# A change to a kernel

A Trainium2 kernel in Tile. Each change is traced through the code before it is run; then its result is given, and at the end why.

## The inputs

From the reference program:

~~~python
D_MODEL = 1024
BATCH = 1
SEQ = 512
DEPTH = 4
N_MIXERS = 4
N_CONV_LAYERS = (DEPTH + 3) // 4
N_HGRN_LAYERS = (DEPTH + 2) // 4
N_MLSTM_LAYERS = (DEPTH + 1) // 4
N_SB_LAYERS = DEPTH // 4
D_FF = 2816
FFN_CONV = 3
CONV_WIDTH = 31
HGRN_EXPAND = 128
HGRN_HEADS = D_MODEL // HGRN_EXPAND
HGRN_FDIM = HGRN_HEADS * HGRN_EXPAND
HGRN_VDIM = D_MODEL // HGRN_HEADS
HGRN_CHUNK = 32
MLSTM_INNER = 2 * D_MODEL
MLSTM_HEADS = 4
MLSTM_HDIM = MLSTM_INNER // MLSTM_HEADS
MLSTM_CONV = 4
MLSTM_QKV_BLOCK = 4
MLSTM_CHUNK = 64
SB_HEADS = 16
SB_HDIM = D_MODEL // SB_HEADS
SB_BLOCK = 128
DN_ALPHA = (2.0 * DEPTH) ** 0.25
DN_BETA = (8.0 * DEPTH) ** -0.25
LN_EPS = 1e-5
RMS_EPS = 1e-6
kernel_name = 'hybrid_interleaved_conditioned_trunk'
~~~

The reference program's inputs, by name, type and shape:

~~~text
x: float32 [1, 512, 1024]
c: float32 [1, 1024]
ada_w: float32 [4, 1024, 6144]
ada_b: float32 [4, 6144]
post_ln_g: float32 [4, 2, 1024]
post_ln_b: float32 [4, 2, 1024]
ffn_w_up: float32 [4, 1024, 5632]
ffn_conv_w: float32 [4, 3, 5632]
ffn_conv_b: float32 [4, 5632]
ffn_w_down: float32 [4, 2816, 1024]
cc_w_pw1: float32 [1, 1024, 2048]
cc_b_pw1: float32 [1, 2048]
cc_dw_w: float32 [1, 31, 1024]
cc_dw_b: float32 [1, 1024]
cc_ln_g: float32 [1, 1024]
cc_ln_b: float32 [1, 1024]
cc_w_pw2: float32 [1, 1024, 1024]
cc_b_pw2: float32 [1, 1024]
hg_lb_logits: float32 [4, 1024]
hg_w_in: float32 [1, 1024, 4096]
hg_norm_g: float32 [1, 128]
hg_w_out: float32 [1, 1024, 1024]
ml_w_up: float32 [1, 1024, 4096]
ml_conv_w: float32 [1, 4, 2048]
ml_conv_b: float32 [1, 2048]
ml_w_q: float32 [1, 512, 4, 4]
ml_w_k: float32 [1, 512, 4, 4]
ml_w_v: float32 [1, 512, 4, 4]
ml_w_gates: float32 [1, 6144, 8]
ml_b_gates: float32 [1, 8]
ml_norm_g: float32 [1, 2048]
ml_skip: float32 [1, 2048]
ml_w_down: float32 [1, 2048, 1024]
sb_w_qkv: float32 [1, 1024, 3072]
sb_w_out: float32 [1, 1024, 1024]
~~~

## The kernel

This version passes the check below. Parts that the changes do not touch are left out, as marked.

~~~python
import math
from contextlib import ExitStack, contextmanager
import numpy as np
import concourse.bass as bass
import concourse.tile as tile
from concourse import mybir
from concourse._compat import with_exitstack
F32 = mybir.dt.float32
F32R = mybir.dt.float32r
AF = mybir.ActivationFunctionType
ALU = mybir.AluOpType
PSUM = bass.MemoryType.PSUM
P = 128
D = 1024
T = 512
KD = D // P
NT = T // P
DEPTH = 4
D_FF = 2816
NF = D_FF // P
ALPHA = (2.0 * DEPTH) ** 0.25
LN_EPS = 1e-5
RMS_EPS = 1e-6
I32 = mybir.dt.int32
CONV_W = 31
CONV_G = 7
CONV_PE = 4 * CONV_G
HC = 32
QKS = 6
STEPS = dict(q0=-1.69, k0=-0.87, z0=-0.6, z1=-0.39, s0=-0.19, w0=0.2, s1=0.3, w1=0.5, m0=1.13)
# ... lines 31 to 40 stand in the diff
CB = 4
FB = 4
WBUFS = 3
TAIL = 3
HEAD = 3
C_CONVW, C_CONVB, C_ADAB, C_PG, C_PB, C_MIX = 0, 132, 176, 224, 240, 256
def pack_up(w):
    k, n = w.shape
    return w.reshape(k // P, P, n // P, P).transpose(2, 1, 0, 3).reshape(n // P, P, (k // P) * P)
def pack_down(w):
    k, n = w.shape
    a = w.reshape(k // (2 * P), 2, P, n // T, T)
    return a.transpose(3, 0, 2, 1, 4).reshape((n // T) * (k // (2 * P)), P, 2 * T)
def cols(v):
    return v.reshape(-1, P).T
def pack(inp):
    a = {k: np.asarray(v) for k, v in inp.items()}
    o = {}
    o["x"] = a["x"].reshape(T, D)
    o["c"] = a["c"].reshape(1, D)
    o["ident"] = np.eye(P, dtype=np.float32)
    for i in range(DEPTH):
        o[f"ada{i}"] = a["ada_w"][i].T.reshape(48, P, D)
        mix = []
# ... lines 65 to 67 left out
        elif i == 1:
            mix = [cols(a["hg_lb_logits"].reshape(-1))]
        elif i == 2:
            mix = [cols(a["ml_conv_w"][0].reshape(-1)), cols(a["ml_conv_b"][0]), cols(a["ml_norm_g"][0]),
                   cols(a["ml_skip"][0])]
        par = np.concatenate(
            [cols(a["ffn_conv_w"][i].reshape(-1)), cols(a["ffn_conv_b"][i]), cols(a["ada_b"][i]),
             cols(a["post_ln_g"][i].reshape(-1)), cols(a["post_ln_b"][i].reshape(-1))] + mix, axis=1)
# ... lines 76 to 83 left out
    dw = np.zeros((CONV_PE, D), np.float32)
# ... lines 85 to 88 left out
    o["hqf"] = pack_up(w[:, :2 * D])
    o["hv"] = pack_down(w[:, 2 * D:3 * D])
    o["hg"] = pack_up(w[:, 3 * D:])
# ... lines 92 to 113 left out
    o["sqk"] = pack_up(w[:, :2 * D])
    o["sv"] = pack_down(w[:, 2 * D:])
# ... lines 116 to 120 left out
class Trunk:
    def __init__(self, ctx, tc, ins, out):
        self.ctx, self.tc, self.nc, self.ins, self.out = ctx, tc, tc.nc, ins, out
        nc = self.nc
        E = ctx.enter_context
        self.const = E(tc.tile_pool(name="const", bufs=1))
        self.wp = E(tc.tile_pool(name="wp", bufs=2))
        self.xp = E(tc.tile_pool(name="xp", bufs=1))
        self.sp = E(tc.tile_pool(name="sp", bufs=2))
        self.ps = E(tc.tile_pool(name="ps", bufs=1, space=PSUM))
# ... lines 131 to 139 left out
        self.sbc = self.const.tile([P, D], F32, name="sbc")
        cb = self.wp.tile([P, D], F32, tag="raw", bufs=3, name="cb")
        nc.sync.dma_start(out=cb, in_=ins["c"].broadcast_to([P, D]))
        nc.scalar.activation(out=self.sbc, in_=cb, func=AF.Silu)
        self.X = [self.xp.tile([P, D], F32, name=f"X{t}") for t in range(NT)]
        self.par = {}
# ... lines 146 to 152 left out
        self.late = 0
# ... lines 154 to 158 left out
    def begin_layer(self, i):
        nc = self.nc
        w = self.ins[f"par{i}"].shape[1]
        par = self.sp.tile([P, 368], F32, tag="par", name=f"par{i}")
        nc.sync.dma_start(out=par[:, :w], in_=self.ins[f"par{i}"])
        self.par[i] = par
        ab = self.sp.tile([P, 48], F32, tag="adab", name=f"adab{i}")
        nc.vector.tensor_copy(ab, par[:, C_ADAB:C_ADAB + 48])
        nc.vector.tensor_scalar(out=ab[:, 8:24], in0=ab[:, 8:24], scalar1=1.0, scalar2=None, op0=ALU.add)
        nc.vector.tensor_scalar(out=ab[:, 32:48], in0=ab[:, 32:48], scalar1=1.0, scalar2=None, op0=ALU.add)
# ... lines 169 to 174 left out
        for j in js:
            self.ada_q.append((i, j, ab, ac))
    def ada_unit(self, pool, bufs):
        nc = self.nc
        i, j, ab, ac = self.ada_q.pop(0)
        raw = pool.tile([P, D], F32, tag="araw", bufs=bufs, name=f"ada{i}_{j}")
        nc.sync.dma_start(out=raw, in_=self.ins[f"ada{i}"][j])
        nc.vector.tensor_tensor_reduce(out=raw, in0=raw, in1=self.sbc, scale=1.0, scalar=ab[:, j:j + 1],
                                       op0=ALU.mult, op1=ALU.add, accum_out=ac[:, j:j + 1])
    def fill(self, n=1):
        for _ in range(n):
            if self.apool is not None and self.ada_q:
# ... lines 187 to 189 left out
    def behind(self):
        with ExitStack() as es:
            for z in self.chain or ():
                es.enter_context(self.tc.issue_after(z.ins))
# ... lines 194 to 198 left out
    def unit(self, w, u, name, gate=None, rowc=None, pool=None, bufs=WBUFS, prio=WPRIO, into=None):
        nc = self.nc
        pool = pool or self.wp
        with self.tc.high_priority(offset=prio):
            raw = self.wp.tile([P, D], F32, tag="raw", bufs=3, name=f"r_{name}_{u}")
            nc.sync.dma_start(out=raw, in_=w[u])
            if gate is not None:
                r = raw.rearrange("p (a c) -> p a c", a=2)
                gr = gate.rearrange("p (a c) -> p a c", a=1).broadcast_to([P, 2, T])
                if rowc is None:
                    nc.vector.tensor_tensor(out=r, in0=r, in1=gr, op=ALU.mult)
                else:
                    nc.vector.scalar_tensor_tensor(out=r, in0=r, scalar=rowc, in1=gr, op0=ALU.mult, op1=ALU.mult)
            return self.parts(raw, f"{name}_{u}", pool, bufs, into)
    def parts(self, raw, name, pool=None, bufs=WBUFS, into=None):
        nc = self.nc
        pool = pool or self.wp
        tile_ = into or (lambda tag, nm: pool.tile([P, D], F32R, tag=tag, bufs=bufs, name=nm))
        hi = tile_("whi", f"wh_{name}")
# ... lines 218 to 221 left out
    def bank(self, name, tag="mm"):
        b = self.turn[tag].pop(0)
        self.turn[tag].append(b)
        return self.ps.tile([P, T], F32, tag=f"bank{b}", name=name)
    @contextmanager
    def together(self, *ready):
        traced = self.nc.cur_bb.bb.instructions
        n = len(traced)
        with self.tc.manual_schedule(engines={mybir.EngineType.PE}), self.tc.high_priority(offset=GPRIO):
# ... lines 231 to 237 left out
    def up_mm(self, ps, hl, c0, c1, ks=range(KD)):
# ... lines 239 to 244 left out
    def up_head(self, w, us, name):
        hl = {}
        for u in us:
            hl[u] = self.unit(w, u, name)
            self.pre[u] = self.bank(f"p_{name}_{u}")
# ... lines 250 to 252 left out
        self.late = 3
    def up(self, w, u, name, fills=1):
        if u in self.pre:
            ps = self.pre.pop(u)
        else:
            if self.late:
                self.late -= 1
                with self.behind():
                    hl = self.unit(w, u, name)
            else:
                hl = self.unit(w, u, name)
            ps = self.bank(f"p_{name}_{u}")
# ... lines 265 to 267 left out
    def ring(self, pool, src, name, keep=False, slots=None):
        nc = self.nc
        memo = {}
        def act(k, h):
            key = k if keep else (k, h)
            if key not in memo:
                with self.tc.high_priority(offset=WPRIO):
                    if slots:
                        ah, al = slots(k)
                    else:
                        ah = pool.tile([P, T], F32R, tag="ah", bufs=8, name=f"{name}h{k}_{h}")
                        al = pool.tile([P, T], F32R, tag="al", bufs=8, name=f"{name}l{k}_{h}")
# ... lines 280 to 284 left out
    def down(self, w, nk, act, name, halves, evict, head=0, tail=0, gate=None, rowc=None, early=0, turn=None, spare=None):
        npair = nk // 2
        def load(h, kp, into=None):
            return self.unit(w, h * npair + kp, name, None if gate is None else gate[:, h * T:(h + 1) * T], rowc, into=into)
        def mm(bank, h, t, kp, hl, first, last):
            for a in range(2):
# ... lines 291 to 293 left out
                for n, (l, r) in enumerate(((ah, wh), (al, wh), (ah, wl))):
                    self.nc.tensor.matmul(bank, l[:, ts_], r, start=(kp == first and a == n == 0),
                                          stop=(kp == last and a == 1 and n == 2))
        if early:
            hls = [load(0, kp) for kp in range(early)]
            for t0 in (0, 2):
                banks = [self.bank(f"pe_{name}_{t0 + t}") for t in range(2)]
                for kp in range(early):
                    for t in range(2):
                        mm(banks[t], 0, t0 + t, kp, hls[kp], 0, early - 1)
                for t in range(2):
                    evict(0, t0 + t, banks[t], True)
            self.psum(**turn)
        for h in range(halves):
            banks = [self.bank(f"p_{name}_{h}_{t}") for t in range(NT)]
            k0 = early if h == 0 else 0
            nh = head if h == 0 else 0
            nt = tail if h == halves - 1 else 0
            end = npair - 1
            hls = [load(h, kp) for kp in range(k0, nh)]
            for t0 in (0, 2):
                for kp in range(k0, nh):
                    for t in (t0, t0 + 1):
                        mm(banks[t], h, t, kp, hls[kp], k0, end)
            for kp in range(max(nh, k0), npair - nt):
                hl = load(h, kp)
                for t in range(NT):
                    mm(banks[t], h, t, kp, hl, k0, end)
            hls = [load(h, kp, spare if kp > npair - nt else None) for kp in range(npair - nt, npair)]
            for t in range(NT):
# ... lines 324 to 335 stand in the diff
                ts_ = slice(t * P, (t + 1) * P)
                wh, wl = (z[:, a * T:(a + 1) * T] for z in hl)
                for n, (l, r) in enumerate(((ah, wh), (al, wh), (ah, wl))):
                    self.nc.tensor.matmul(bank, l[:, ts_], r, start=(kp == first and a == n == 0),
                                          stop=(kp == last and a == 1 and n == 2))
        for h, kps in early:
            hls = [load(h, kp) for kp in kps]
            for t0 in (0, 2):
                banks = [self.bank(f"pe_{name}_{h}_{t0 + t}") for t in range(2)]
                for kp, hl in zip(kps, hls):
                    for t in range(2):
                        mm(banks[t], h, t0 + t, kp, hl, kps[0], kps[-1])
                    if kp == kps[-1]:
                        for t in range(2):
                            evict(h, t0 + t, banks[t], True)
                    yield
        banks = [self.bank(f"p_{name}_0_{t}") for t in range(NT)]
        for kp in bridge:
            hl = load(0, kp)
# ... lines 355 to 361 stand in the diff
                for kp, hl in zip(left[h], hls[h]):
                    mm(bank, h, t, kp, hl, left[h][0] if h else bridge[0], left[h][-1])
                evict(h, t, bank)
    def gate_rows(self, ep, i, which, tag="tr"):
        nc = self.nc
        gc = self.adac[i][:, (16 if which == 0 else 40):]
        gb = ep.tile([P, D], F32, name=f"gate{i}_{which}")
        if not (which == 1 and i):
            for q in range(2):
                dg = self.sp.tile([P, T], F32, tag="u", bufs=4, name=f"dg{i}_{which}_{q}")
                for j in range(4):
                    nc.vector.tensor_scalar(out=dg[:, j * P:(j + 1) * P], in0=self.ident,
                                            scalar1=gc[:, 4 * q + j:4 * q + j + 1], scalar2=None, op0=ALU.mult)
                ps = self.bank(f"gb{i}_{which}_{q}", tag)
                nc.tensor.matmul(ps, self.onesr.bitcast(F32), dg, start=True, stop=True)
                nc.scalar.copy(gb[:, q * T:(q + 1) * T], ps)
            return gb
        name = f"dg{i}_{which}"
        raw = self.wp.tile([P, D], F32, tag="raw", bufs=3, name=f"r_{name}")
# ... lines 381 to 384 left out
        for q in range(2):
            ps = self.bank(f"gb{i}_{which}_{q}", tag)
# ... lines 387 to 390 left out
    def post_rows(self, i, which, tile):
        nc = self.nc
        rows = []
        for n in ("png", "pnb"):
            r = tile(f"{n}{i}_{which}")
            nc.sync.dma_start(out=r, in_=self.ins[f"{n}{i}"][which:which + 1, :].broadcast_to([P, D]))
            rows.append(r)
        return rows
    def settle(self):
        nc = self.nc
        if self.due is None:
            return
        g, b = self.post_rows(*self.due, lambda n: self.wp.tile([P, D], F32, tag="raw", bufs=3, name=n))
        self.due = None
        for t in range(NT):
            nc.vector.tensor_tensor(out=self.X[t], in0=self.X[t], in1=g, op=ALU.mult)
            nc.vector.tensor_tensor(out=self.X[t], in0=self.X[t], in1=b, op=ALU.add)
    def mod_cols(self, i, which, prev):
# ... lines 409 to 411 left out
        sc = ac[:, (8 if which == 0 else 32):][:, :KD]
        if prev is None:
            return sc, sh
# ... lines 415 to 417 left out
        GB = self.sp.tile([P, 2 * KD], F32, tag="GB", name=f"GB{i}_{which}")
        nc.vector.tensor_tensor(out=GB[:, :KD], in0=g, in1=sc, op=ALU.mult)
        nc.vector.tensor_tensor(out=GB[:, KD:], in0=b, in1=sc, op=ALU.mult)
        nc.vector.tensor_tensor(out=GB[:, KD:], in0=GB[:, KD:], in1=sh, op=ALU.add)
        return GB[:, :KD], GB[:, KD:]
    def new_h(self, name):
        self.hh = self.xp.tile([P, KD, T], F32R, tag="hh", name=f"hh_{name}")
        self.hl = self.xp.tile([P, KD, T], F32R, tag="hl", name=f"hl_{name}")
    def make_h(self, n, t, G, B, name):
        nc = self.nc
        ts_ = slice(t * P, (t + 1) * P)
        for q in range(2):
            ps = self.trbank(f"tr_{name}_{t}_{q}")
# ... lines 431 to 433 left out
            hf = self.sp.tile([P, 4, P], F32, tag="u", bufs=4, name=f"hf_{name}_{t}_{q}")
            for j in range(4):
# ... lines 436 to 439 left out
                else:
                    nc.vector.tensor_scalar(out=hf[:, j, :], in0=ps[:, j * P:(j + 1) * P], scalar1=G[:, k:k + 1],
                                            scalar2=B[:, k:k + 1], op0=ALU.mult, op1=ALU.add)
# ... lines 443 to 446 left out
    def first_h(self, i, w=None, us=(), name=None):
        nc, tc = self.nc, self.tc
        G, B = self.mod_cols(i, 0, None)
        self.new_h("first")
        with tc.tile_pool(name="start", bufs=1, side="right", reuse_waits="tile") as st:
            hl = []
            for u in us:
                self.pre[u] = self.bank(f"p_{name}_{u}")
            for k in range(KD):
# ... lines 456 to 466 left out
                if k < len(us):
                    hl.append(self.unit(w, us[k], name, pool=st, bufs=len(us), prio=0))
                    self.up_mm(self.pre[us[k]], hl[k], 0, T, range(k + 1))
    def sub_end(self, ep, i, which, nxt, bias=None, gate=None, due=True):
        nc = self.nc
        name = f"{i}{which}"
        assert self.due is None or not due
        if gate is None:
            gate = self.gate_rows(ep, i, which)
        if nxt is None:
            pg, pb = self.post_rows(i, which, lambda n: ep.tile([P, D], F32, name=n))
# ... lines 478 to 480 left out
        if bias is not None:
            nc.vector.tensor_tensor(out=bias, in0=bias, in1=gate, op=ALU.mult)
            for t in range(NT):
                nc.vector.scalar_tensor_tensor(out=self.X[t], in0=self.X[t], scalar=ALPHA, in1=bias, op0=ALU.mult, op1=ALU.add)
            alpha = 1.0
        if nxt is not None:
            G, B = self.mod_cols(nxt[0], nxt[1], (i, which))
        st = {}
        begun = set()
        def evict(h, t, ps, partial=False):
            hs = slice(h * T, (h + 1) * T)
            a = 1.0 if (h, t) in begun else alpha
            if partial:
                begun.add((h, t))
                nc.vector.scalar_tensor_tensor(out=self.X[t][:, hs], in0=self.X[t][:, hs], scalar=a, in1=ps,
                                               op0=ALU.mult, op1=ALU.add)
                return
            if h == 0:
                st[t] = self.sp.tile([P, 2, 6], F32, tag="st", bufs=4, name=f"st_{name}_{t}")
            X = self.X[t]
            nc.vector.scalar_tensor_tensor(out=X[:, hs], in0=X[:, hs], scalar=a, in1=ps, op0=ALU.mult, op1=ALU.add)
# ... lines 502 to 505 left out
            if nxt is None:
                for q in range(2):
# ... lines 508 to 510 left out
                    nc.vector.scalar_tensor_tensor(out=X[:, hs], in0=X[:, hs], scalar=mv[:, 2:3], in1=pb[:, hs],
                                                   op0=ALU.mult, op1=ALU.add)
# ... lines 513 to 518 left out
        return gate, evict
    def rstd(self, st, name):
# ... lines 521 to 523 left out
        nc.vector.tensor_scalar(out=mv[:, 1:2], in0=mv[:, 1:2], scalar1=LN_EPS, scalar2=None, op0=ALU.add)
# ... lines 525 to 528 left out
    def normalise(self, o, x, mv, split=True):
        nc = self.nc
        for q in range(2):
            hs = slice(q * T, (q + 1) * T)
            if q == 0 and split:
                nc.vector.tensor_scalar(out=o[:, hs], in0=x[:, hs], scalar1=mv[:, 2:3], scalar2=mv[:, 3:4],
                                        op0=ALU.mult, op1=ALU.add)
            else:
                nc.scalar.activation(out=o[:, hs], in_=x[:, hs], func=AF.Identity, scale=mv[:, 2:3], bias=mv[:, 3:4])
    def conformer(self, nxt):
# ... lines 539 to 547 left out
        with tc.tile_pool(name="cf", bufs=1, reuse_waits="tile") as op, ExitStack() as es, \
                tc.tile_pool(name="cd", bufs=1, space=bass.MemoryType.DRAM) as dr:
            par = op.tile([P, 288], F32, name="cpar")
            nc.sync.dma_start(out=par, in_=ins["cpar"])
            tm = op.tile([P, NT, D], F32, name="tm")
            st = [op.tile([P, KD, 6], F32, name=f"cst{t}") for t in range(NT)]
            cf = es.enter_context(tc.tile_pool(name="cg", bufs=1, reuse_waits="tile"))
# ... lines 555 to 568 left out
            for j in range(KD):
# ... lines 570 to 575 left out
                nc.vector.scalar_tensor_tensor(out=u[:, pad:pad + T], in0=pa, scalar=bp1(j), in1=sg, op0=ALU.add, op1=ALU.mult)
# ... lines 577 to 593 left out
                nc.vector.tensor_scalar(out=o, in0=u[:, :T], scalar1=dww(0, j), scalar2=dwb(j), op0=ALU.mult, op1=ALU.add)
                for tap in range(1, nd):
                    nc.vector.scalar_tensor_tensor(out=o, in0=u[:, tap:tap + T], scalar=dww(tap, j), in1=o,
                                                   op0=ALU.mult, op1=ALU.add)
                nc.vector.tensor_tensor(out=o, in0=pc, in1=o, op=ALU.add)
# ... lines 599 to 601 left out
            es.close()
            cf = es.enter_context(tc.tile_pool(name="ch", bufs=1, reuse_waits="tile"))
# ... lines 604 to 608 left out
            for j in range(KD):
# ... lines 610 to 614 left out
                us.append(v)
            bias = cf.tile([P, D], F32, name="bpw2")
            nc.sync.dma_start(out=bias, in_=ins["bpw2"].broadcast_to([P, D]))
            gate, evict = self.sub_end(cf, i, 0, nxt, bias)
            act = self.ring(cf, us, "cu", keep=True)
            self.down(ins["pw2"], KD, act, "pw2", 2, evict, tail=TAIL, gate=gate,
                      spare=lambda tag, nm: cf.tile([P, D], F32R, tag="tw", bufs=4, name=nm))
    def hgrn(self, nxt):
# ... lines 623 to 625 left out
        par = self.par[i]
        with tc.tile_pool(name="hg", bufs=1, reuse_waits="tile") as op, ExitStack() as es:
            og = [op.tile([P, T], F32, name=f"og{k}") for k in range(H)]
            ng = op.tile([P, 1], F32, name="hng")
            nc.sync.dma_start(out=ng, in_=ins["hng"])
            vs = es.enter_context(ExitStack())
            vp = vs.enter_context(tc.tile_pool(name="hv", bufs=1, side="right", reuse_waits="tile"))
            hp = es.enter_context(tc.tile_pool(name="hh", bufs=1, reuse_waits="tile"))
            rst = hp.tile([P, T], F32, name="rst")
# ... lines 635 to 640 left out
            lb = hp.tile([P, 8, H], F32, name="lb")
            mx, sm = lb[:, 4, :], lb[:, 5, :]
# ... lines 643 to 648 left out
            nc.vector.tensor_tensor(out=sm, in0=lb[:, 0, :], in1=lb[:, 1, :], op=ALU.add)
            for l in range(2, DEPTH):
                nc.vector.tensor_tensor(out=sm, in0=sm, in1=lb[:, l, :], op=ALU.add)
            nc.vector.reciprocal(out=sm, in_=sm)
            for l in range(i + 1):
                nc.vector.tensor_tensor(out=lb[:, l, :], in0=lb[:, l, :], in1=sm, op=ALU.mult)
            cum = lb[:, 6, :]
            nc.vector.tensor_copy(cum, lb[:, 0, :])
            for l in range(1, i + 1):
                nc.vector.tensor_tensor(out=cum, in0=cum, in1=lb[:, l, :], op=ALU.add)
            nc.vector.tensor_tensor(out=cum, in0=cum, in1=lb[:, 0, :], op=ALU.subtract)
            oml = lb[:, 7, :]
            nc.vector.tensor_scalar(out=oml, in0=cum, scalar1=-1.0, scalar2=1.0, op0=ALU.mult, op1=ALU.add)
            v = [[vp.tile([P, T], F32, tag="va", bufs=8, name=f"hv{t}_{h}") for h in range(2)] for t in range(NT)]
            def put_v(h, t, ps):
# ... lines 664 to 669 stand in the diff
            NC = T // HC
            c3 = lambda ap: ap.rearrange("p (n c) -> p n c", c=HC)
            at = lambda ap, x: c3(ap)[:, :, x:x + 1]
            bc = lambda ap: ap.broadcast_to([P, NC, HC])
            pj, SG, run = {}, {}, {}
            def project_q(hd):
                pq = self.up(ins["hqf"], hd, "hqf", fills=0)
                E, Q = wt("E", hd, 1), wt("Q", hd, QB)
                nc.scalar.activation(out=E, in_=pq, func=AF.Sigmoid)
                nc.vector.tensor_tensor(out=Q, in0=pq, in1=E, op=ALU.mult)
                pj[hd] = Q,
            def project_f(hd):
                pf = self.up(ins["hqf"], H + hd, "hqf", fills=0)
                F, K, G = wt("F", hd, QB), wt("K", hd, QB), wt("G", hd, QB)
                nc.scalar.activation(out=F, in_=pf, func=AF.Sigmoid)
# ... lines 685 to 688 left out
                pj[hd] += F, K, G
            def open_gate(hd):
                pg = self.up(ins["hg"], hd, "hg", fills=0)
                SG[hd] = vp.tile([P, T], F32, tag="SG", bufs=3, name=f"SG{hd}")
# ... lines 693 to 695 left out
            def decay(hd, Q, F, K, G):
                nc.scalar.activation(out=F, in_=F, func=AF.Ln)
                nc.scalar.activation(out=G, in_=G, func=AF.Ln)
                nc.vector.tensor_tensor(out=F, in0=F, in1=G, op=ALU.add)
                B = wt("B", hd, 1)
                nc.vector.tensor_tensor_scan(out=B, data0=rst, data1=F, initial=0.0, op0=ALU.mult, op1=ALU.add)
                ex = hp.tile([P, 3, NC], F32, tag="ex", bufs=2, name=f"ex{hd}")
                fl = lambda z: ex[:, z, :].rearrange("p (n c) -> p n c", c=1)
                bl, br = at(B, HC - 1), at(B, HC // 2 - 1)
                nc.vector.tensor_tensor(out=fl(2), in0=bl, in1=br, op=ALU.subtract)
                nc.vector.tensor_copy(fl(0), br)
                nc.vector.tensor_copy(fl(1), bl)
                nc.scalar.activation(out=ex, in_=ex, func=AF.Exp)
                QP, KP, QD, KD_ = wt("QP", hd), wt("KP", hd), wt("QD", hd), wt("KD", hd)
                nc.vector.tensor_tensor(out=c3(G), in0=c3(B), in1=bc(br), op=ALU.subtract)
                nc.scalar.activation(out=B, in_=G, func=AF.Exp)
                nc.vector.tensor_tensor(out=QP, in0=Q, in1=B, op=ALU.mult)
                nc.scalar.activation(out=F, in_=G, func=AF.Exp, scale=-1.0)
                nc.vector.tensor_tensor(out=KP, in0=K, in1=F, op=ALU.mult)
                nc.vector.tensor_tensor(out=c3(KD_), in0=c3(KP), in1=bc(fl(2)), op=ALU.mult)
                nc.vector.tensor_tensor(out=c3(QD), in0=c3(QP), in1=bc(fl(0)), op=ALU.mult)
                return QP, KP, QD, KD_, ex[:, 1, :]
            def mix(hd, stag, QP, KP, QD, KD_, dec):
                pk = self.bank(f"hkz{hd}", "sc")
# ... lines 720 to 726 left out
                    bs = slice(b * P, (b + 1) * P)
                    nc.tensor.matmul(pS[:, bs], KP[:, bs], QP[:, bs], start=True, stop=True)
                sT = wt("sT", hd)
                nc.vector.tensor_tensor(
                    out=sT.bitcast(I32).rearrange("p (b t) -> p b t", b=NT),
                    in0=pS.bitcast(I32).rearrange("p (b t) -> p b t", b=NT),
                    in1=msk.rearrange("p (b t) -> p b t", b=1).broadcast_to([P, NT, P]), op=ALU.bitwise_and)
                vh = [v[b][hd // 4][:, (hd % 4) * P:(hd % 4 + 1) * P] for b in range(NT)]
                yield
                pv = [self.bank(f"hkv{hd}_{r}", "kv") for r in range(4)]
                for b in range(NT):
                    bs = slice(b * P, (b + 1) * P)
                    for r in range(4):
                        if 4 * b + r < NC - 1:
                            rs = slice(32 * r, 32 * r + 32)
# ... lines 742 to 752 stand in the diff
                    bs = slice(b * P, (b + 1) * P)
                    nc.tensor.matmul(po[:, bs], sT[:, bs], vh[b], start=(b == 0), stop=False)
                yield
                for n in range(NC):
                    b, r = divmod(n, 4)
                    nc.tensor.matmul(po[32 * r:32 * r + 32, b * P:(b + 1) * P], QD[:, n * HC:(n + 1) * HC], Ss[n],
                                     start=False, stop=(b == NT - 1), tile_position=(0, 32 * r))
                sq = wt("sT", f"sq{hd}")
                nc.scalar.activation(out=sq, in_=po, func=AF.Square)
                ms = hp.tile([P, 8], F32, tag="ms", bufs=2, name=f"ms{hd}")
                nc.vector.tensor_reduce(out=ms[:, 0:4], in_=sq.rearrange("p (b d) -> p b d", b=NT),
                                        axis=mybir.AxisListType.X, op=ALU.add)
                nc.vector.tensor_scalar(out=ms[:, 0:4], in0=ms[:, 0:4], scalar1=1.0 / P, scalar2=RMS_EPS,
                                        op0=ALU.mult, op1=ALU.add)
                nc.gpsimd.tensor_tensor(out=ms[:, 4:8], in0=ms[:, 0:4], in1=self.mhalf[:, 0:4], op=ALU.pow)
                ob = wt("ob", hd, 1)
                for b in range(NT):
                    nc.scalar.mul(ob[:, b * P:(b + 1) * P], po[:, b * P:(b + 1) * P], ms[:, 4 + b:5 + b])
                yield
                pt = self.bank(f"hot{hd}", "sc")
                for b in range(NT):
                    nc.tensor.transpose(pt[:, b * P:(b + 1) * P], ob[:, b * P:(b + 1) * P], self.ident)
                nc.vector.tensor_tensor(out=og[hd], in0=pt, in1=SG[hd], op=ALU.mult)
                yield
            def decays(pr, act):
                if act is not None:
# ... lines 779 to 792 stand in the diff
                a, b = 2 * pr, 2 * pr + 1
                end = pr == H // 2 - 1
                us = [(project_q, a), (project_f, a), (open_gate, a), (project_q, b), (project_f, b), (open_gate, b)]
                if end:
                    us = us[:2] + us[3:5] + [us[2], us[5]]
                for z, (fn, hd) in enumerate(us):
                    todo.append((6 * pr + z, lambda fn=fn, hd=hd: last.update(x=fn(hd))))
                d = 6 * pr + (4 if end else 6)
                todo.append((d - 0.1, lambda pr=pr, end=end: decays(pr, None if end else last["x"])))
                for hd, ts_ in ((a, HA_END if end else HA), (b, HB_END if end else HB)):
                    for z, t in enumerate(ts_):
                        todo.append((d + t + 0.001 * z, lambda hd=hd: next(run[hd])))
            for z in range(6):
                todo.append((6 * H // 2 + z / 2, lambda: next(dn)))
            todo.sort(key=lambda x: x[0])
            with tc.manual_schedule(engines={mybir.EngineType.PE}):
                for _, fn in todo:
# ... lines 810 to 815 stand in the diff
    def mlstm(self, nxt):
        nc, tc, ins = self.nc, self.tc, self.ins
        i = 2
        H, DH, NM = 4, 512, 16
        par = self.par[i]
        cw = lambda tap, m: par[:, C_MIX + tap * NM + m:C_MIX + tap * NM + m + 1]
        cb, ngc, skc = ((lambda m, o=o: par[:, C_MIX + o + m:C_MIX + o + m + 1]) for o in (64, 80, 96))
        offs = [0, 512, 896, 1152]
        with tc.tile_pool(name="mx", bufs=1, reuse_waits="tile") as mp, \
                tc.tile_pool(name="md", bufs=1, space=bass.MemoryType.DRAM) as dr:
            xc = [mp.tile([P, T], F32, name=f"xc{m}") for m in range(NM)]
            with tc.tile_pool(name="ma", bufs=1, reuse_waits="tile") as ap:
                vd = [dr.tile([2, P, D], F32, name=f"mvd{h}") for h in range(H)]
                Sr = [ap.tile([P, 1280], F32, name=f"Sr{h}") for h in range(H)]
                self.psum(mm="012", at="34", sm="5", tr="67")
# ... lines 831 to 843 left out
                pG = self.bank("mgates", "sm")
# ... lines 845 to 849 left out
                def scores(hd, ys):
                    for sb in range(NT):
                        n = T - sb * P
                        ps = self.bank(f"ms{hd}_{sb}", "at")
# ... lines 854 to 863 left out
                gate = self.gate_rows(mp, i, 0)
                for hd in range(H):
# ... lines 866 to 869 left out
                    for q in range(4):
# ... lines 871 to 875 left out
                        if m == 3:
                            self.turn["at"].append(2)
                        nc.scalar.activation(out=o, in_=px, func=AF.Identity, scale=cw(3, m), bias=cb(m))
                        for s in (1, 2, 3):
                            nc.vector.scalar_tensor_tensor(out=o[:, s:], in0=px[:, :T - s], scalar=cw(3 - s, m),
                                                           in1=o[:, s:], op0=ALU.mult, op1=ALU.add)
# ... lines 882 to 898 left out
                        if q % 2 == 0:
                            ys.append([ap.tile([P, w], F32R, tag=n, bufs=2, name=f"{n}{m}")
                                       for n, w in (("whi", D), ("wlo", D), ("ph", 1280), ("pl", 1280))])
                        xh, xl, yh, yl = (z[:, q % 2 * T:(q % 2 + 1) * T] for z in ys[-1])
                        wh, wl = (z[:, D + q % 2 * P:D + (q % 2 + 1) * P] for z in ys[-1][2:])
# ... lines 904 to 915 left out
                        vs = ap.tile([P, T], F32, tag="y", bufs=4, name=f"mvs{m}")
                        nc.scalar.copy(vs, ps)
                        for u in range(2):
                            nc.sync.dma_start(out=vd[hd][u].rearrange("p (b c) -> p b c", b=2)[:, :, q * P:(q + 1) * P],
                                              in_=vs[:, 2 * u * P:2 * (u + 1) * P].rearrange("p (b c) -> p b c", b=2))
# ... lines 921 to 928 left out
                    if hd == 1:
                        self.settle()
                gs = self.sp.tile([P, T], F32, tag="u", bufs=4, name="gs")
                nc.scalar.copy(gs, pG)
                u4 = lambda nm: self.sp.tile([P, T], F32, tag="u", bufs=4, name=nm)[0:4, :]
                gi, gf, ga = u4("gi"), u4("gf"), u4("ga")
                gb = ap.tile([P, 32 + 4 * P], F32, tag="bd", bufs=1, name="gb")[0:4, 0:T]
                for z, dst in ((0, gi), (1, gf)):
                    ps = self.trbank(f"mg{z}")
                    nc.tensor.matmul(ps[0:4, :], msel[:, 4 * z:4 * z + 4], gs, start=True, stop=True)
                    nc.vector.tensor_scalar(out=dst, in0=ps[0:4, :], scalar1=bg[:, z:z + 1], scalar2=None, op0=ALU.add)
# ... lines 940 to 944 left out
                nc.vector.tensor_tensor_scan(out=ga, data0=on4, data1=gf, initial=0.0, op0=ALU.mult, op1=ALU.add)
                nc.vector.tensor_tensor(out=gi, in0=gi, in1=ga, op=ALU.subtract)
                nc.vector.tensor_tensor_scan(out=gb, data0=on4, data1=gi, initial=0.0, op0=ALU.mult, op1=ALU.max)
                nc.vector.tensor_tensor(out=ga, in0=ga, in1=gb, op=ALU.add)
# ... lines 949 to 957 left out
                self.turn["at"].append(5)
                scores(H - 1, ys)
                for hd in range(H):
# ... lines 961 to 963 left out
                    for sb in range(NT):
                        n = T - sb * P
                        e = self.sp.tile([P, T], F32, tag="u", bufs=4, name=f"me{hd}_{sb}")
                        nc.vector.tensor_scalar(out=e[:, :n], in0=pM[:, sb * P:], scalar1=cols_[:, 0, sb, hd:hd + 1],
                                                scalar2=0.0, op0=ALU.add, op1=ALU.min)
# ... lines 969 to 975 left out
                    for sb in range(NT):
                        for z in (ph, pl):
                            nc.tensor.matmul(pd[:, sb * P:], self.onesr, z[:, offs[sb]:offs[sb] + T - sb * P],
                                             start=(sb == 0 and z is ph), stop=(sb == NT - 1 and z is pl))
                    rc = ap.tile([P, 4, NT], F32, tag="rc", bufs=2, name=f"rc{hd}")
                    ju = self.sp.tile([P, T], F32, tag="u", bufs=4, name=f"ju{hd}")[:, 0:P]
                    for t in range(NT):
                        nc.vector.tensor_tensor_reduce(out=ju, in0=pd[:, t * P:(t + 1) * P], in1=self.ident, scale=1.0, scalar=0.0,
                                                       op0=ALU.mult, op1=ALU.add, accum_out=rc[:, 2, t:t + 1])
# ... lines 985 to 987 left out
                    vu = [self.unit(vd[hd], u, f"mv{hd}", pool=ap, bufs=2) for u in range(2)]
                    hn = [ap.tile([P, DH], F32, tag="y", bufs=4, name=f"hn{hd}_{t}") for t in range(NT)]
                    for t in range(NT):
                        pn = self.bank(f"mn{hd}_{t}", "at")
# ... lines 992 to 996 left out
                        st = self.sp.tile([P, 2, 6], F32, tag="st", bufs=4, name=f"mst{hd}_{t}")
                        mv = self.sp.tile([P, 4], F32, tag="mv", bufs=4, name=f"mmv{hd}_{t}")
# ... lines 999 to 1002 left out
                        nc.vector.tensor_scalar(out=mv[:, 1:2], in0=mv[:, 1:2], scalar1=LN_EPS, scalar2=None, op0=ALU.add)
# ... lines 1004 to 1008 left out
                    for q in range(4):
# ... lines 1010 to 1014 left out
                        nc.vector.scalar_tensor_tensor(out=xc[m], in0=pt, scalar=ngc(m), in1=xc[m], op0=ALU.mult, op1=ALU.add)
# ... lines 1016 to 1020 left out
            with tc.tile_pool(name="mb", bufs=1, reuse_waits="tile") as bp:
                self.psum(mm="012345", tr="67")
                gate, evict = self.sub_end(bp, i, 0, nxt, gate=gate)
                self.down(ins["mdn"], NM, self.ring(bp, xc, "mu"), "mdn", 2, evict, tail=TAIL, gate=gate,
                          spare=lambda tag, nm: bp.tile([P, D], F32R, tag="tw", bufs=4, name=nm))
    def stick(self, nxt):
# ... lines 1027 to 1030 left out
        with tc.tile_pool(name="so", bufs=1, reuse_waits="tile") as op, ExitStack() as es:
            so = []
            kp = es.enter_context(tc.tile_pool(name="sk", bufs=1, reuse_waits="tile"))
            v = [kp.tile([P, D], F32, name=f"sv{t}") for t in range(NT)]
            last = []
            def put_v(h, t, ps):
                last.append(nc.scalar.copy(v[t][:, h * T:(h + 1) * T], ps))
            hid = lambda k, h: (self.hh[:, k, :], self.hl[:, k, :])
            self.down(ins["sv"], KD, hid, "sv", 2, put_v, head=HEAD)
            self.settle()
# ... lines 1041 to 1051 left out
            with tc.issue_after(last[-1].ins):
                nc.scalar.preload_act_table_set("natural_log_exp_and_others")
            gate = self.gate_rows(op, i, 0, "mm")
            free = [(kp, f"n{j}") for j in range(QKS)] + [(op, f"o{j}") for j in range(2 * KD)]
            def slot(name, keep=False):
                s = next(f for f in free if not keep or f[0] is op)
# ... lines 1058 to 1061 left out
            def drop(name):
                s = z_slot.pop(name)
                free.insert(sum(f[0] is kp for f in free) if s[0] is kp else len(free), s)
# ... lines 1065 to 1091 left out
            def scores(p, hh, qs, ks, kx):
                zt = kp.tile([P, 1280], F32, tag="zt", bufs=ZTB, name=f"zt{p}{hh}")
                for g, (s0, s1) in enumerate(seg):
                    zb = self.bank(f"z{g}_{p}{hh}", "z")
                    for sb in range(NT):
                        lo, hi = max(s0, offs[sb]), min(s1, offs[sb] + T - sb * P)
                        if lo < hi:
                            t0 = sb * P + lo - offs[sb]
                            for kk in (ks, kx):
                                nc.tensor.matmul(zb[:, lo - s0:hi - s0], kk[hh][:, sb * P:(sb + 1) * P],
                                                 qs[hh][:, t0:t0 + hi - lo], start=(kk is ks), stop=(kk is kx))
# ... lines 1103 to 1106 left out
            def softplus(p, hh, zt):
# ... lines 1108 to 1113 left out
                nc.vector.scalar_tensor_tensor(out=sp_, in0=zt, scalar=0.0, in1=sp_, op0=ALU.max, op1=ALU.add)
# ... lines 1115 to 1119 left out
            def weigh(p, hh, zt, sh, sl):
                cb = [self.bank(f"c{g}_{p}{hh}", "c") for g in range(3)]
                ct = [cb[0], cb[1][:, 0:384], cb[2][:, 0:256], cb[1][:, 384:512]]
                for sb in ORD:
                    n = T - sb * P
                    for sc in range(sb, NT):
                        o = (sc - sb) * P
                        for part in (sh, sl):
                            nc.tensor.matmul(ct[sb][:, o:n], negu if sc == sb else negone,
                                             part[:, offs[sc]:offs[sc] + T - sc * P],
                                             start=(sc == sb and part is sh), stop=(sc == NT - 1 and part is sl))
                    g = (0, None, 2, 1)[sb]
                    if g is not None:
                        s_ = slice(*seg[g])
                        nc.vector.tensor_tensor(out=zt[:, s_], in0=cb[g][:, :seg[g][1] - seg[g][0]], in1=zt[:, s_],
                                                op=ALU.add)
# ... lines 1136 to 1139 left out
            def mix(p, av):
                po = self.bank(f"so{p}", "z")
                for sb in range(NT):
                    n = T - sb * P
                    for hh in range(2):
                        c = (2 * p + hh) * HD
                        nc.tensor.matmul(po[HD * hh:HD * hh + HD, sb * P:], v[sb][:, c:c + HD], av[hh][:, offs[sb]:offs[sb] + n],
                                         start=(sb == 0), stop=(sb == NT - 1), tile_position=(0, HD * hh))
                so.append([slot(f"so{z}{p}", True) for z in "hl"])
                nc.scalar.copy(so[p][0], po)
                nc.vector.tensor_tensor(out=so[p][1], in0=po, in1=so[p][0].bitcast(F32), op=ALU.subtract)
            qk, zt, sp = {}, {}, {}
            def step(n, p):
# ... lines 1153 to 1163 left out
                else:
                    mix(p, [zt[p, 0], zt[p, 1]])
            for _, n, p in sorted((p + o, n, p) for p in range(KD) for n, o in STEPS.items()):
                step(n, p)
            es.close()
            op = es.enter_context(tc.tile_pool(name="sf", bufs=1, reuse_waits="tile"))
            gate, evict = self.sub_end(op, i, 0, nxt, gate=gate)
            self.down(ins["swo"], KD, lambda k, h: so[k], "swo", 2, evict, tail=TAIL, gate=gate,
                      early=3, turn=dict(mm="012345", tr="67"),
                      spare=lambda tag, nm: op.tile([P, D], F32R, tag="tw", bufs=4, name=nm))
    def ffn(self, i, nxt):
        nc, tc = self.nc, self.tc
        par = self.par[i]
        up_w, dn_w = self.ins[f"fup{i}"], self.ins[f"fdn{i}"]
        with tc.tile_pool(name=f"g{i}", bufs=1, reuse_waits="tile") as gp:
            gs = [gp.tile([P, T], F32, name=f"g{i}_{j}") for j in range(NF)]
            self.apool, self.abufs = gp, FB
            self.flush(i, 40)
            def conv(ps, m, nm):
                o = self.sp.tile([P, T], F32, tag="u", bufs=4, name=f"{nm}{i}_{m}")
                w = [par[:, C_CONVW + tap * 44 + m:C_CONVW + tap * 44 + m + 1] for tap in range(3)]
                nc.scalar.activation(out=o, in_=ps, func=AF.Identity, scale=w[2], bias=par[:, C_CONVB + m:C_CONVB + m + 1])
                for s in (1, 2):
                    nc.vector.scalar_tensor_tensor(out=o[:, s:], in0=ps[:, :T - s], scalar=w[2 - s], in1=o[:, s:],
                                                   op0=ALU.mult, op1=ALU.add)
                return o
            self.up_head(up_w, [0, NF, 1], f"f{i}")
            for j in range(NF):
                pg = self.up(up_w, j, f"f{i}")
                cg = conv(pg, j, "cg")
                pv = self.up(up_w, NF + j, f"f{i}", fills=2 if j < 4 else 1)
                cv = conv(pv, NF + j, "cv")
                nc.scalar.activation(out=cg, in_=cg, func=AF.Silu)
                nc.vector.tensor_tensor(out=gs[j], in0=cg, in1=cv, op=ALU.mult)
                if j == 10:
                    self.settle()
                if j == NF - 4:
                    gate = self.gate_rows(gp, i, 1)
            self.flush(99, 0)
            self.apool = None
            gate, evict = self.sub_end(gp, i, 1, nxt, gate=gate)
            self.down(dn_w, NF, self.ring(gp, gs, f"gr{i}"), f"d{i}", 2, evict, tail=TAIL, gate=gate,
                      spare=lambda tag, nm: gp.tile([P, D], F32R, tag="araw", bufs=FB, name=nm))
@with_exitstack
def trunk_kernel(ctx, tc, ins, out, layers=range(DEPTH), parts=("mix", "ffn")):
    k = Trunk(ctx, tc, ins, out)
    todo = [(i, w) for i in layers for w in (0, 1) if ("mix", "ffn")[w] in parts]
    started = set()
    for n, (i, w) in enumerate(todo):
        nxt = todo[n + 1] if n + 1 < len(todo) else None
        for l in ([i] if w == 0 and n > 0 else (i, i + 1) if w == 1 else (i,)):
            if l not in started and l in list(layers):
                started.add(l)
                k.begin_layer(l)
        if n == 0:
# ... lines 1219 to 1222 left out
            else:
                with tc.tile_pool(name="start", bufs=1, reuse_waits="tile") as st:
                    k.flush(i, 48, st, 8)
                G, B = k.mod_cols(i, w, None)
# ... lines 1227 to 1233 left out
def launch(inputs, **kw):
# ... lines 1235 to 1240 left out
    out = nc.dram_tensor("out_0_dram", (T, D), F32, kind="ExternalOutput").ap()
# ... lines 1242 to 1244 left out
    return r.results[0]["out_0_dram"].reshape(1, T, D)
def kernel(**inputs):
    return launch(inputs)
~~~

## The check

Each version is built for the chip and then run in the instruction-level simulator with its race detector on. The run must end, and the outputs must be finite and agree with the reference within bounds. A version can fail by a data race, a semaphore race, a deadlock, NaN or inf, wrong values, a read of memory that it has not written, or a refusal by the build. The simulator fills memory that was never written with NaN and refuses most reads of bytes that still belong to an earlier tile. Tile gives a tile its slot at its first write; tiles of one tag take their slots in the order in which the code first writes them, while other ready work may be reordered; a deadlock over slots is found when the kernel is built.

## Change 1, to the kernel above

~~~diff
--- before.py
+++ after.py
@@ -31,10 +31,11 @@
 ORD = (0, 1, 3, 2)
 WPRIO = 150
 GPRIO = 40
-HA = (1.5, 1.5, 2.5, 2.5, 3.5, 4.5)
-HB = (2.52, 3.52, 3.53, 4.9, 4.9, 5.9)
-HA_END = (1.5, 1.5, 2.5, 2.5, 3.5, 4.5)
-HB_END = (2.52, 3.52, 3.53, 4.9, 4.9)
+HA = (1.6, 1.7, 2.3, 2.6, 4.3, 5.8)
+HB = (2.4, 3.1, 4.32, 5.4, 6.3, 8.0)
+HA_END = (1.5, 1.5, 2.2, 2.7, 3.7, 4.7)
+HB_END = (2.22, 2.8, 3.72, 4.8, 4.9)
+SPRIO = 200
 SB = 15
 QB = 3
 ZTB, SPB, SHB, SLB = 4, 2, 1, 1
@@ -324,12 +325,12 @@
                 for q, kp in enumerate(range(npair - nt, npair)):
                     mm(banks[t], h, t, kp, hls[q], k0, end)
                 evict(h, t, banks[t])
-    def down_late(self, w, nk, act, name, evict, early, bridge, gate=None, rowc=None):
+    def down_late(self, w, nk, act, name, evict, early, bridge, gate=None, rowc=None, spare=None):
         npair = nk // 2
         left = [[kp for kp in range(npair) if not any(h == z and kp in k for z, k in early)] for h in range(2)]
         left[0] = [kp for kp in left[0] if kp not in bridge]
-        def load(h, kp):
-            return self.unit(w, h * npair + kp, name, None if gate is None else gate[:, h * T:(h + 1) * T], rowc)
+        def load(h, kp, into=None):
+            return self.unit(w, h * npair + kp, name, None if gate is None else gate[:, h * T:(h + 1) * T], rowc, into=into)
         def mm(bank, h, t, kp, hl, first, last):
             for a in range(2):
                 ah, al = act(2 * kp + a, h)
@@ -355,7 +356,8 @@
             for t in range(NT):
                 mm(banks[t], 0, t, kp, hl, bridge[0], left[0][-1])
         yield
-        hls = [[load(h, kp) for kp in left[h]] for h in range(2)]
+        last = [(h, kp) for h in range(2) for kp in left[h]][-2:]
+        hls = [[load(h, kp, spare if (h, kp) in last else None) for kp in left[h]] for h in range(2)]
         for t in range(NT):
             for h in range(2):
                 bank = self.bank(f"p_{name}_1_{t}") if h else banks[t]
@@ -664,6 +666,7 @@
                 nc.scalar.copy(v[t][h], ps)
             hid = lambda k, h: (self.hh[:, k, :], self.hl[:, k, :])
             self.down(ins["hv"], KD, hid, "hv", 2, put_v, head=HEAD)
+            self.settle()
             self.psum(mm="01", sc="2", kv="3456", sm="7")
             def wt(tag, hd, bufs=2):
                 return hp.tile([P, T], F32, tag=tag, bufs=bufs, name=f"{tag}{hd}")
@@ -742,11 +745,12 @@
                             nc.tensor.matmul(pv[r][:, bs], kt[rs, bs], vh[b][rs, :], start=True, stop=True,
                                              tile_position=(32 * r, 0))
                 Ss = [S0]
-                for n in range(NC - 1):
-                    Sn = hp.tile([P, P], F32, tag="S", bufs=SB, name=f"S{hd}_{n}")
-                    nc.vector.scalar_tensor_tensor(out=Sn, in0=Ss[n], scalar=dec[:, n:n + 1],
-                                                   in1=pv[n % 4][:, n // 4 * P:(n // 4 + 1) * P], op0=ALU.mult, op1=ALU.add)
-                    Ss.append(Sn)
+                with tc.high_priority(offset=SPRIO):
+                    for n in range(NC - 1):
+                        Sn = hp.tile([P, P], F32, tag="S", bufs=SB, name=f"S{hd}_{n}")
+                        nc.vector.scalar_tensor_tensor(out=Sn, in0=Ss[n], scalar=dec[:, n:n + 1],
+                                                       in1=pv[n % 4][:, n // 4 * P:(n // 4 + 1) * P], op0=ALU.mult, op1=ALU.add)
+                        Ss.append(Sn)
                 yield
                 po = self.bank(f"ho{hd}", "sm")
                 for b in range(NT):
@@ -779,14 +783,16 @@
                     with tc.issue_after(act.ins):
                         nc.scalar.preload_act_table_set("natural_log_exp_and_others")
                 for hd in (2 * pr, 2 * pr + 1):
-                    run[hd] = mix(hd, "sc" if hd % 2 else "sm", *decay(hd, *pj.pop(hd)))
-                if pr == 1:
-                    self.settle()
+                    with tc.high_priority(offset=SPRIO + 100 if act is None and hd % 2 == 0 else 0):
+                        dec = decay(hd, *pj.pop(hd))
+                    run[hd] = mix(hd, "sc" if hd % 2 else "sm", *dec)
             gate, evict = self.sub_end(op, i, 0, nxt, gate=self.gate_rows(op, i, 0, "mm"), due=False)
             free = [(tag, QB) for _ in range(QB) for tag in "QFKG"] + [("QP", 2), ("QP", 2), ("KP", 2), ("KP", 2)]
             slot = lambda k: [hp.tile([P, T], F32R, tag=tag, bufs=n, name=f"hos{k}{tag}") for tag, n in free[2 * k:2 * k + 2]]
+            late = {}
             dn = self.down_late(ins["hwo"], KD, self.ring(None, og, "ho", keep=True, slots=slot), "hwo", evict,
-                                [(1, (0, 1, 2))], (0, 1, 2), gate=gate, rowc=ng)
+                                [(1, (0, 1)), (0, (0,))], (1, 2), gate=gate, rowc=ng,
+                                spare=lambda tag, nm: late["p"].tile([P, D], F32R, tag="tw", bufs=4, name=nm))
             todo = []
             last = {}
             for pr in range(H // 2):
@@ -810,6 +816,8 @@
                     fn()
             self.due = i, 0
             next(run[H - 1])
+            vs.close()
+            late["p"] = es.enter_context(tc.tile_pool(name="hw", bufs=1, side="right", reuse_waits="tile"))
             self.psum(mm="345601", tr="27")
             for _ in dn:
                 pass
~~~

### Trace

1. The hunks, in order.
- Constants: `HA`, `HB`, `HA_END`, `HB_END` get new step times; `SPRIO = 200` is new. They decide the order in which the `mix` generators claim banks 2 to 7 and the hp tags.
- `down_late`: new `spare`, and `load` takes `into`.
- `down_late`, remainder: the last two remaining units go to `spare`, tag `tw`.
- `hgrn`: `self.settle()` moves to just after the `hv` down projection (tag `raw`, X tiles).
- `mix`: the S chain goes under a priority.
- `decays`: the old settle goes and `decay` gets a priority; `early` becomes `[(1, (0, 1)), (0, (0,))]`, `bridge` becomes `(1, 2)`.
- Tail: `vs.close()`, then a right-side pool `hw` for `tw`.

2. Number of stages in `mix`. Five yields are printed: after `vh`, after the S chain, after the `po` diagonal matmuls, after `ob`, after `og`. `HA` makes six `next` calls, and `HB_END` five plus `next(run[H - 1])`. Six calls without StopIteration that still reach the `og` write need exactly one more yield, inside the left-out lines 720 to 726. So pk is in stage 1 and the pS matmuls are done by stage 2. Stage 3 is pv and the S chain, stage 4 allocates `po = self.bank(f"ho{hd}", "sm")`, stage 5 finishes po and reads it, and stage 6 does pt and og. The parameter `stag` appears in no printed line of `mix`, and pS has no printed allocation, so pS takes its bank through `stag`, in stage 1 or 2.

3. Banks. `self.psum(mm="01", sc="2", kv="3456", sm="7")` makes `sm` a single bank. `bank` hands out tag `bank7` from a pool with `bufs=1`. `run[hd] = mix(hd, "sc" if hd % 2 else "sm", *dec)` puts pS of even heads on bank 7 and pS of odd heads on bank 2; every po is on bank 7.

4. Steady pairs, with times relative to d. Even head: s1 1.6, s2 1.701, s3 2.302, s4 2.603, s5 4.304, s6 5.805. Odd head: s1 2.4, s2 3.101, s3 4.322, s4 5.403, s5 6.304, s6 8.005. Bank 7 holds pS(even) from 1.7, po(even) from 2.603 to 4.304, po(odd) from 5.403 to 6.304, and the next pair's pS at 7.701. Each claim follows the PE work that ends the one before it. This closes for pairs 0 to 1 and 1 to 2, whose d are 6, 12 and 18.

5. Does the S ring also close there? Each head takes NC - 1 = 15 tiles with `SB = 15`. The odd head's chain at 4.322 follows the even head's stage 5 at 4.304; the next even chain at 8.302 follows 6.304. This closes.

6. SG has three slots. SG(3) is traced at time 11 and needs SG(0), read at 6 + 5.805 = 11.805. In between only one `mm` bank is held, and the next projection is at 12, so PE reaches 11.805. SG(4) at 14 needs SG(1), read at 14.005, before the projection at 15. This closes.

7. Last pair: is the spacing still 6? `d = 6 * pr + (4 if end else 6)` gives 18 for pr = 2 and 22 for pr = 3, a gap of 4. Head 5 (odd, pr = 2): s3 22.322, s4 23.403, s5 24.304, s6 26.005. Head 6 (even, `HA_END`): s1 23.5, s2 23.501, s3 24.202, s4 24.703, s5 25.704.

8. Order on bank 7 after sorting:
- 23.403: head 5 runs `nc.tensor.matmul(po[:, bs], sT[:, bs], vh[b], start=(b == 0), stop=False)`, and po(5) takes bank 7.
- 23.5 / 23.501: head 6 writes pS into bank 7 by `nc.tensor.matmul(pS[:, bs], KP[:, bs], QP[:, bs], start=True, stop=True)`.
- 24.304: head 5 runs the `po[32 * r:32 * r + 32, ...]` matmuls, then `sq` and `ob` read po(5).

pS(6) is a new tile of tag `bank7`, whose one slot is released only after the last access of po(5), the `nc.scalar.mul` reads at 24.304. Those reads wait for head 5's second matmul group.

9. Can PE run that group before pS(6)? The whole list runs under `with tc.manual_schedule(engines={mybir.EngineType.PE})`, so PE instructions stay in code order and 23.501 precedes 24.304. Hence pS(6) on PE waits for the slot, the slot waits for readers of po(5), and these wait for PE matmuls behind pS(6). The priorities cover only DVE and ACT work in the S chain and `decay`, and cannot turn this order. The cycle stands.

10. Does the old table give the same cycle, which would show the model to be wrong? Old `HB` placed s4 and s5 at 4.9: 22.903 and 22.904 for head 5, both ahead of 23.5, and s6 at 23.905 on bank 2. The model accepts the old table and rejects the new one. Whether pS sits in stage 1 or 2 makes no difference, since both fall between 23.403 and 24.304.

11. Remaining places: `down_late`. `npair` is 4. The early part yields 2·2 + 2·1 = 6 times, matching the six `next(dn)`. `left` is [[3], [2, 3]]. For half 0, start is at kp 1 and stop at kp 3; for half 1, 2 and 3. `begun` gives factor 1.0 to (0, t) and (1, t) after their partials. Early acts read og 0 to 3 only; og 5 arrives at 26.005, before the bridge. `last` is (1, 2) and (1, 3), four `tw` tiles in four slots. Counts close.

12. The tail: `late["p"]` is set before the remaining loads, since the sixth yield precedes the bridge. `vs.close()` follows the traced last use of v and SG, in `next(run[H - 1])`. The `hw` pool needs 4·4 KiB = 16 KiB where `vp` held at least 8·2 + 3·2 = 22 KiB. This closes.

13. Settle: X is multiplied before any evict of this layer, and `g` and `b` take two of the three `raw` slots, as in-order allocations that DVE work releases. This closes.

14. Weighing. The bank 7 cycle is fixed by code order on one engine and a one-slot tag, so it holds on every schedule, and a slot deadlock is met at build, before any value is computed. The remaining uncertainty is the left-out lines 720 to 726, but `stag` can be used only there. The forecast is a deadlock: pS of head 6 waiting on po of head 5.

Verdict before the run: it deadlocks (chance of passing: 5 in 100).

### Result

The version deadlocked.

~~~text
DeadlockException: Deadlock detected!
Tile par3_13804 (needed by I-13805, InstDMACopy from kernel.py::164) is waiting for a slot of tag 'par' of pool 'sp' (bufs=2); all of that tag's slots are held by par1_1827, par2_7373.
Tile SG7_6666 (needed by I-6667, InstActivation from kernel.py::696) is waiting for a slot of tag 'SG' of pool 'hv' (bufs=3); all of that tag's slots are held by SG4_5905, SG5_6163, SG6_6556.
Tile wh_hwo_1_7052 (needed by I-7053, InstTensorCopy from kernel.py::219) is waiting for a slot of tag 'whi' of pool 'wp' (bufs=3); all of that tag's slots are held by wh_hwo_0_6954, wh_hwo_4_6697, wh_hwo_5_6704.
Tile hS6_6681 (needed by I-6682, InstMatmult from kernel.py::731) is waiting for a slot of tag 'bank7' of pool 'ps' (bufs=1); all of that tag's slots are held by ho5_6669.
Tile r_hwo_6_7126 (needed by I-7127, InstDMACopy from kernel.py::205) is waiting for a slot of tag 'raw' of pool 'wp' (bufs=3); all of that tag's slots are held by r_hwo_1_7049, r_hwo_2_7080, r_hwo_3_7119.
Tile QD7_6516 (needed by I-6524, InstTensorTensor from kernel.py::719) is waiting for a slot of tag 'QD' of pool 'hh' (bufs=2); all of that tag's slots are held by QD5_6211, QD6_6495.
If the tiles on a line above must be live at the same time, raise bufs= for their tag or give some of them another tag.
  line 1255, in kernel: return launch(inputs)
  line 1250, in launch: with tile.TileContext(nc) as tc:
~~~

## Trying a fix

Step 8 found it: hS6_6681 wants bank7, bufs=1, held by ho5_6669. Head 5's stage 5 must precede 23.5, but its single-slot ob needs head 4's transposes first. Moving `HB` stage 5 to 5.45 and `HA` stage 6 to 5.3 supplies both orders.

~~~diff
--- before.py
+++ after.py
@@ -32,6 +32,6 @@
 WPRIO = 150
 GPRIO = 40
-HA = (1.6, 1.7, 2.3, 2.6, 4.3, 5.8)
-HB = (2.4, 3.1, 4.32, 5.4, 6.3, 8.0)
+HA = (1.6, 1.7, 2.3, 2.6, 4.3, 5.3)
+HB = (2.4, 3.1, 4.32, 5.4, 5.45, 8.0)
 HA_END = (1.5, 1.5, 2.2, 2.7, 3.7, 4.7)
 HB_END = (2.22, 2.8, 3.72, 4.8, 4.9)
~~~

Head 4's transposes fall at 23.305, po(5) opens at 23.403 and its last readers follow at 23.454, before head 6 at 23.5. The S, sT and SG rings release no later than before. Head 6's ob still waits for head 5's transposes at 26.005, but po(7) claims bank 7 only at 26.803, so no cycle forms. The risk is a fault in the left-out `mix` lines or in the late right-side pool, neither reached before; it weighs little. Chance of passing: 86 in 100.

The patched version passed the check.

The run confirms that the two moved times together let the build finish and the outputs agree; it tests neither alone, and the patched version was not run on a chip. The patch cures the fault. It gives up the spacing in every pair but the last: odd stage 5 now follows stage 4 by 0.051. A separate table for pair 2 would confine that. The forecast's "neither reached before" is false of `mix`: tiles of heads 5 and 6 from it stand in the message. The late pool had been reached in tracing too: `r_hwo_6` is the raw tile of unit (1, 2), which is loaded after `hw` is opened. The message shows no slot given out in that pool.

## Why change 1 failed

A one-slot bank that two interleaved generators share is free only after the last read of its tile. Under `manual_schedule` no PE work traced after the next claim may be needed for that read. This follows from the code and the message.

The old `HB` protected the same `mix` call: it had both stages 4 and 5 of head 5 at 22.903 and 22.904, before 23.5.

The one slot of `ob` adds a second order. An odd head's `ob` waits for the even head's transposes, so with stage 6 of `HA` left at 5.8, at 23.805, moving `HB` alone would by the same rule leave a cycle (not run). The old `HA` had those transposes at 22.505, before head 5's stage 5.

On a chip. The build stops while the instructions are being ordered, so no program exists and nothing reaches a chip.

The trace in hindsight. Steps 7 to 9 decided it, naming the very pair that the message reports. Step 2 rested on left-out lines for `stag` and the place of `pS`; the message's `bank7` for `hS6` settles the bank, not the stage.

Steps 5 and 6 tested only the steady pairs. In the last pair head 6's S chain, at 24.202, precedes head 5's stage 5 at 24.304, with all 15 slots of `S` taken; in the patched version that stage comes first, at 23.454. The message does not list tag `S`, so whether that order alone would stop the build is not run. `SG7` at 23 still comes before head 4's read in the patched version, now at 23.305, and that version passed. The trace did not follow tag `ob`, whose single slot limits how a repair may move the stages.

To carry over. When step times of interleaved generators change under a manual PE order, list claim and last use for every tag whose slots can all be taken, the one-slot tags first, bank or SBUF, across the irregular last pair as well as the steady ones. Check that no PE instruction that waits on such a claim, directly or through another engine, comes before PE work that the awaited release needs.
